# A change to a kernel

A Trainium2 kernel in Tile. Each change is traced through the code before it is run; then its result is given, and at the end why.

## The inputs

From the reference program:

~~~python
D_MODEL = 1024
BATCH = 1
SEQ = 512
DEPTH = 2
GRID_W = 64
CTX_LEN = 256
N_MIXERS = 3
N_MOD = 9
D_FF = 2816
MACARON_W = 0.5
NORM_EPS = 1e-6
NEG_INF = -1e9
DA_HEADS = 8
DA_HEAD_DIM = 64
DA_Q_BLOCK = 128
ROPE_BASE = 10000.0
ROPE_PAIRS = DA_HEAD_DIM // 4
NA_HEADS = 16
NA_HEAD_DIM = D_MODEL // NA_HEADS
NA_ROWS = 8
NA_COLS = 16
RW_HEAD = 64
RW_HEADS = D_MODEL // RW_HEAD
RW_DECAY_LORA = 64
RW_AAA_LORA = 64
RW_GATE_LORA = 160
RW_LN_EPS = 64e-5
kernel_name = 'hybrid_diffattn_natten_rwkv7_dit'
_drawn_inputs = setup_inputs
def setup_inputs(seed: int = 0) -> dict:
    key = jax.random.key(seed)
    ks = iter(jax.random.split(key, 48))
    f32 = jnp.float32
    D, F = D_MODEL, D_FF
    n_a, n_b, n_c = [len(range(m, DEPTH, N_MIXERS)) for m in range(N_MIXERS)]
    def nrm(shape, scale):
        return jax.random.normal(next(ks), shape, f32) * scale
    def gain(shape):
        return 1.0 + nrm(shape, 0.05)
    return {
        'x': nrm((BATCH, SEQ, D), 1.0),
        'c': nrm((BATCH, D), 1.0),
        'ctx': nrm((BATCH, CTX_LEN, D), 1.0),
        'c_ctx': nrm((D,), 1.0),
        'ada_w': nrm((DEPTH, D, N_MOD * D), 0.5 * D ** -0.5),
        'ada_b': nrm((DEPTH, N_MOD * D), 0.02),
        'norm_g': gain((DEPTH, 6, D)),
        'ffn_w_in': nrm((DEPTH, 2, D, 2 * F), D ** -0.5),
        'ffn_w_out': nrm((DEPTH, 2, F, D), F ** -0.5),
        'da_w_in': nrm((n_a, D, 3 * D), D ** -0.5),
        'da_w_out': nrm((n_a, D, D), D ** -0.5),
        'da_lambda': nrm((n_a, 4, DA_HEAD_DIM), 0.1),
        'da_subln_g': gain((n_a, 2 * DA_HEAD_DIM)),
        'na_w_in': nrm((n_b, D, 3 * D), D ** -0.5),
        'na_w_out': nrm((n_b, D, D), D ** -0.5),
        'na_rpb': nrm((n_b, NA_HEADS, 2 * NA_ROWS - 1, 2 * NA_COLS - 1), 0.2),
        'rw_mu': jax.random.uniform(next(ks), (n_c, 6, D), f32),
        'rw_w_in': nrm((n_c, D, 3 * D), D ** -0.5),
        'rw_w_out': nrm((n_c, D, D), D ** -0.5),
        'rw_w0': jax.random.uniform(next(ks), (n_c, 2, D), f32, -6.0, -1.0),
        'rw_w1': nrm((n_c, 2, D, RW_DECAY_LORA), D ** -0.5),
        'rw_w2': nrm((n_c, 2, RW_DECAY_LORA, D), 0.1 * RW_DECAY_LORA ** -0.5),
        'rw_a0': nrm((n_c, 2, D), 0.1),
        'rw_a1': nrm((n_c, 2, D, RW_AAA_LORA), D ** -0.5),
        'rw_a2': nrm((n_c, 2, RW_AAA_LORA, D), RW_AAA_LORA ** -0.5),
        'rw_g1': nrm((n_c, D, RW_GATE_LORA), D ** -0.5),
        'rw_g2': nrm((n_c, RW_GATE_LORA, D), RW_GATE_LORA ** -0.5),
        'rw_k_k': 0.85 + nrm((n_c, D), 0.05),
        'rw_k_a': gain((n_c, D)),
        'rw_r_k': nrm((n_c, RW_HEADS, RW_HEAD), 0.1),
        'rw_ln_g': gain((n_c, D)),
        'rw_ln_b': nrm((n_c, D), 0.02),
    }
def setup_inputs(seed=0):
    import zlib
    import numpy as np
    out = dict(_drawn_inputs(seed))
    spreads = {}
    factors = {'da_subln_g': 3.453, 'na_rpb': 5.283}
    for name, (base, spread) in spreads.items():
        noise = np.random.default_rng([zlib.crc32(name.encode()), seed]).standard_normal(out[name].shape)
        drawn = base * np.exp(spread * noise) if base else spread * noise
        out[name] = __import__('jax').numpy.asarray(drawn.astype(out[name].dtype))
    for name, factor in factors.items():
        out[name] = (out[name] * factor).astype(out[name].dtype)
    return out
~~~

## The kernel

This version passes the check below. Parts that the changes do not touch are left out, as marked.

~~~python
import math
from contextlib import ExitStack
import concourse.bass as bass
import concourse.tile as tile
from concourse import mybir
from concourse.masks import make_identity
from concourse._compat import with_exitstack
STAGE = 0
F32 = mybir.dt.float32
F32R = mybir.dt.float32r
BF16 = mybir.dt.bfloat16
AF = mybir.ActivationFunctionType
# ... lines 13 to 16 left out
P = 128
D = 1024
KC = D // P
DFF = 2816
NF = DFF // P
NCTX = 256
NLAT = 512
NTOK = NCTX + NLAT
NT = NTOK // P
EPS = 1e-6
# ... lines 27 to 32 stand in the diff
PAT1 = "qqVkkkVV"
PROG0 = "SF1F2b"
PROG1 = "SF1F2b"
MODLAG = 3
W1 = 4
W2 = 2
PASSES = ((0, 0), (0, 1), (1, 0))
@with_exitstack
def kernel_body(
    ctx: ExitStack,
# ... lines 43 to 51 left out
    da_w_out: bass.AP,
# ... lines 53 to 55 left out
    na_w_out: bass.AP,
# ... lines 57 to 60 left out
):
    nc = tc.nc
    const = ctx.enter_context(tc.tile_pool(name="const", bufs=1))
    wpool = ctx.enter_context(tc.tile_pool(name="wpool", bufs=3))
    upool = ctx.enter_context(tc.tile_pool(name="upool", bufs=1))
    psg = ctx.enter_context(tc.tile_pool(name="psg", bufs=2, space=PSUM))
    psy = ctx.enter_context(tc.tile_pool(name="psy", bufs=3, space=PSUM))
    dram = ctx.enter_context(tc.tile_pool(name="dram", bufs=1, space=DRAM))
# ... lines 69 to 77 left out
    pick32 = pick.bitcast(F32)
    nc.vector.memset(pick32, 0.0)
    nc.vector.memset(pick32[:, 0, 0:1], 1.0)
    nc.vector.memset(pick32[:, 1, 1:2], 1.0)
    sel = const.tile([4, 2, P], F32R, name="sel")
    for j in range(2):
        nc.vector.tensor_tensor(
# ... lines 85 to 92 stand in the diff
    pdr = [[dram.tile([P, 2, 384], F32, name=f"pr{i}_{g}") for g in range(EARLY)] for i in range(2)]
    mdram = [[dram.tile([2, D], F32, name=f"md{l}_{m}") for m in range(9)] for l in range(2)]
    def psum_g(name):
        return psg.tile([P, 512], F32, tag="g", name=name)
    def psum_y(name):
        return psy.tile([P, 2 * 512], F32, tag="y", name=name)
    def wraw(shape, name):
        return wpool.tile(shape, F32, tag="raw", name=name)
    def split(src, shape, name, dst=None):
        if dst is None:
            hi = wpool.tile(shape, F32R, tag="whi", name=name + "h")
            lo = wpool.tile(shape, F32R, tag="wlo", name=name + "l")
        else:
            hi, lo = dst
        nc.scalar.copy(hi, src)
        nc.vector.tensor_tensor(out=lo, in0=src, in1=hi.bitcast(F32), op=ALU.subtract)
        return hi, lo
    def mm3(ps, lhs, rhs, first=True, last=True):
        for n, (i, j) in enumerate(PASSES):
            nc.tensor.matmul(ps, lhsT=lhs[i], rhs=rhs[j], start=first and n == 0, stop=last and n == 2)
    svec = const.tile([P, 2 * KC], F32, name="svec")
# ... lines 114 to 116 left out
    s4 = const.tile([P, 2, 4, KC], F32R, name="s4")
    nc.vector.memset(s4.bitcast(F32), 0.0)
    split(s2, None, "", (s4[:, 0, 0:2, :], s4[:, 0, 2:4, :]))
    nc.scalar.copy(s4[:, 1, 0:2, :], s2)
    finished = set()
    g_index = {0: 0, 1: 0, 2: 1, 3: 2, 4: 2, 5: 3, 6: 4, 7: 4, 8: 5}
    def mod_combine(m, sb, ps, gg):
        nc.vector.tensor_tensor(out=sb, in0=ps, in1=sb, op=ALU.add)
# ... lines 125 to 137 left out
    def mods_direct(pool, l, m, scratch):
# ... lines 139 to 160 left out
        hl = split(sb, [4, D], f"mh{l}{m}")
# ... lines 162 to 170 left out
    def mods_steps(pool, l, m, both):
        for hf in range(2):
# ... lines 173 to 188 left out
            hl = []
# ... lines 190 to 202 left out
            ops = [(j, x) for j, pr in enumerate(hl) for x in pr]
# ... lines 204 to 209 left out
    def rows_for(pool, l, m, kinds, tag, rows):
        for j in kinds:
            if (tag, j) not in rows:
                r = pool.tile([P, D], F32, tag=f"{tag}0" if j == 0 else "R1", name=f"{tag}{j}_{l}{m}")
                nc.sync.dma_start(r, mdram[l][m][j].partition_broadcast(P))
                rows[tag, j] = r
    def kind(t):
        return 1 if t < 2 else 0
    def rstd_of(pool, src, junk, name):
        ss = pool.tile([P, 1], F32, tag="ss", name=name + "s", bufs=4)
        nc.scalar.activation(junk, src, AF.Square, scale=1.0 / 32.0, accum_out=ss)
        r = pool.tile([P, 1], F32, tag="rs", name=name + "r", bufs=4)
        nc.gpsimd.tensor_scalar(r, ss, 1.0, EPS, ALU.mult, ALU.add)
        nc.gpsimd.tensor_tensor(out=r, in0=r, in1=mhalf, op=ALU.pow)
        return r
# ... lines 225 to 236 left out
    def to_sums(pool, t, first, un, ps, sums, name):
        tt, sub, add = nc.vector.tensor_tensor, ALU.subtract, ALU.add
# ... lines 239 to 246 left out
        ta = pool.tile([P, 2, 4, P], F32, tag="R1", name=name + "ta")
        tb = pool.tile([P, 2, 4, P], F32, tag="R1", name=name + "tb")
# ... lines 249 to 268 left out
    def u_rows(pool, tiles, hs, uns, rows, pss, name, sums=None, rs=None):
# ... lines 270 to 286 left out
    def load_h(pool, t, src, name):
        h = pool.tile([P, D], F32, tag="h", name=name)
        nc.sync.dma_start(h, src)
        return h
    class Work:
        def __init__(self):
            self.gens = []
        def add(self, g):
            self.gens.append(g)
        def step(self, n=1):
            for _ in range(n):
                while self.gens:
                    try:
                        next(self.gens[0])
                        break
                    except StopIteration:
                        self.gens.pop(0)
        def until(self, done):
            while self.gens and not done <= finished:
                self.step()
        def drain(self):
            while self.gens:
                self.step()
# ... lines 310 to 318 left out
    late = []
    def late_step(n=1):
        for _ in range(n):
            while late:
                if next(late[0], "end") == "end":
                    late.pop(0)
                else:
                    break
# ... lines 327 to 332 left out
    class FirstGemm:
        def __init__(self, pool, l, j, sets, name, early=EARLY):
            self.pool, self.nm, self.w = pool, name, ffn_w_in[l, j]
            self.t1, self.t2 = sets[0][0], sets[1][0]
            self.n = len(sets[0]) * P
            self.slot = (2 * l + j) % 2
            self.early = early
            self.items = [("E", g, 0) for g in range(early)]
            for g in range(NF // 2):
                self.items += [("R" if g < early else "F", g, x) for x in (0, 1)]
            self.raws, self.ops, self.preps = {}, {}, {}
            self.sums = None
        def load(self, i):
            if i >= len(self.items) or i in self.raws:
                return
            kind_, g, x = self.items[i]
            nm = f"{self.nm}r{i}"
            if kind_ == "E":
                r = wraw([P, 2, KC, P], nm)
                for x in range(2):
                    c = x * DFF + g * 256
                    nc.sync.dma_start(r[:, x], self.w[:, c : c + P].rearrange("(k p) n -> p k n", p=P))
            else:
                r = wraw([P, KC, 256], nm)
                c = x * DFF + g * 256
                nc.sync.dma_start(r, self.w[:, c : c + 256].rearrange("(k p) n -> p k n", p=P))
            self.raws[i] = r
        def prep(self, i):
            kind_, g, x = self.items[i]
            self.load(i)
            r, pool, nm = self.raws[i], self.pool, f"{self.nm}{i}"
            ops = self.ops[i] = {}
            if kind_ == "E":
                for x in range(2):
                    ops[x] = split(r[:, x], [P, KC, P], f"{nm}s{x}")
                    yield
                return
            a12, a21, a22 = r[:, 4:8, 0:P], r[:, 0:4, P:256], r[:, 4:8, P:256]
            a11 = r[:, 0:4, 0:P]
            s12 = pool.tile([P, 2, 4, P], F32, tag="s12", name=nm + "s12")
            s34 = pool.tile([P, 2, 4, P], F32, tag="s34", name=nm + "s34")
            tt = nc.gpsimd.tensor_tensor
            tt(out=s12[:, 0], in0=a21, in1=a22, op=ALU.add)
            tt(out=s12[:, 1], in0=s12[:, 0], in1=a11, op=ALU.subtract)
            tt(out=s34[:, 0], in0=a11, in1=a21, op=ALU.subtract)
            tt(out=s34[:, 1], in0=a12, in1=s12[:, 1], op=ALU.subtract)
            yield
            if kind_ == "F":
                ops["A1"] = split(r[:, :, 0:P], [P, KC, P], nm + "a1")
            else:
                ops["p1"] = pool.tile([P, self.n], F32, tag="p1", name=nm + "p")
                nc.sync.dma_start(ops["p1"], pdr[self.slot][g][:, x, 0 : self.n])
            yield
            ops["S12"] = split(s12, [P, 2, 4, P], nm + "b")
            yield
            ops["S34"] = split(s34, [P, 2, 4, P], nm + "c")
            yield
            ops["A22"] = [pool.tile([P, 4, P], F32R, tag="a22" + y, name=nm + "d" + y) for y in "hl"]
            split(a22, None, "", ops["A22"])
            yield
# ... lines 393 to 398 left out
        def start(self):
            self.load(0)
            self.load(1)
            self.step(0)
# ... lines 403 to 419 left out
            sa = [pool.tile([P, 384], F32, tag="hf", name=f"{nm}s{x}")[:, 0:n] for x in range(2)]
# ... lines 421 to 431 left out
        def group(self, i, kind_, g, x, work):
# ... lines 433 to 437 left out
            add = lambda out, a, b: nc.vector.tensor_tensor(out=out, in0=a, in1=b, op=ALU.add)
# ... lines 439 to 455 left out
            else:
                add(u2, Y, o["p1"])
            nx()
            work.step(1)
            ZW = psum_y(nm + "Z")
# ... lines 461 to 463 left out
            add(c[1][:, 0:n], u2, Z)
            add(c[1][:, n:], c[1][:, 0:n], W)
            add(u2, u2, W)
            nx()
            work.step(1)
            Z = psum_g(nm + "Z2")[:, 0:n]
            self.prod(Z, o["A22"], self.cols(self.t2, 0))
            add(c[1][:, 0:n], c[1][:, 0:n], Z)
# ... lines 472 to 475 left out
            W = psum_g(nm + "W2")[:, 0:n]
# ... lines 477 to 479 left out
            add(c[0][:, n:], u2, W)
# ... lines 481 to 483 left out
            else:
                nc.vector.tensor_tensor(out=sa[:, 0, f0:], in0=sa[:, 0, f0:], in1=c[0][:, f0:], op=ALU.mult)
                c0 = self.t1 * P
                nc.sync.dma_start(hdr[self.slot][2 * g][:, c0 + f0 : c0 + 2 * n], sa[:, 0, f0:])
                nc.sync.dma_start(hdr[self.slot][2 * g + 1][:, c0 : c0 + 2 * n], sa[:, 1, :])
            work.step(1)
        def run(self, more, work):
# ... lines 491 to 496 stand in the diff
                if kind_ == "E":
                    self.early_pair(i, g)
                    continue
                if late or pool.kind != "mid":
                    while late:
                        late_step()
                    pool.overlay("mid")
                    self.sums = more[1]
                self.group(i, kind_, g, x, work)
            pool.overlay("post")
    def second_gemm(pool, src, w_out, sets, nk, name, l, m_gate, nxt, more, work, rate, load_src, h_in=False):
        pend = {}
        rows = {}
        wcache = {}
        raws = {}
# ... lines 512 to 515 left out
        for si, tiles in enumerate(sets):
            order = list(range(nk)) if si % 2 == 0 else list(range(nk))[::-1]
            plan += [(si, b, bi) for bi, b in enumerate(blocks_of(order))]
        seq = [(si, k) for si, b, _ in plan for k in b]
        def load_w(q):
            if q >= len(seq):
                return
            si, k = seq[q]
            if (si, k // 2) in raws:
                return
            if si == 1 and k >= nk - ST:
                return
            ro = wraw([P, 2, D], f"{name}o{si}{k}")
            k0 = k // 2 * 256
            nc.sync.dma_start(ro, w_out[k0 : k0 + 256, :].rearrange("(j p) n -> p j n", p=P))
            raws[si, k // 2] = ro
        hraw = {}
        def load_o(q):
            if q >= len(seq) or q in hraw:
                return
            si, k = seq[q]
            n = len(sets[si]) * P
            c0 = sets[si][0] * P
            h = pool.tile([P, 384], F32, tag="hf", name=f"{name}h{si}{k}")
            nc.sync.dma_start(h[:, 0:n], src[k][:, c0 : c0 + n])
            hraw[q] = h
        def prep(q):
            si, k = seq[q]
            n = len(sets[si]) * P
            load_w(q)
            load_o(q)
            if si == 1 and k >= nk - ST:
                wo = wcache[k]
            else:
                wo = wcache[k] = split(raws[si, k // 2][:, k % 2, :], [P, D], f"{name}w{si}{k}")
            hh = [pool.tile([P, 384], F32R, tag="h" + y, name=f"{name}h{y}{si}{k}") for y in "hl"]
            split(hraw[q][:, 0:n], None, "", [y[:, 0:n] for y in hh])
            load_w(q + 2)
            load_o(q + 1)
            load_o(q + 2)
            pend[si, k] = (hh, wo)
        q = 0
        for _ in plan[0][1]:
            prep(q)
            q += 1
        ys, hs = {}, {}
        after = None
        for pi, (si, b, bi) in enumerate(plan):
            tiles = sets[si]
            last = pi + 1 == len(plan) or plan[pi + 1][0] != si
# ... lines 566 to 570 left out
            elif nxt is not None and nxt[1] != 3:
                after = FirstGemm(pool, nxt[0], nxt[1] // 6, more[0], f"f{nxt[0]}{nxt[1] // 6}")
                after.start()
            if bi == nk // 4:
                for t in tiles:
                    hs[t] = load_h(pool, t, load_src(t), f"{name}i{t}")
            if last:
                need = {(l, m_gate)} | ({nxt, (nxt[0], nxt[1] + 1)} if nxt is not None else set())
                work.until(need)
                kinds = sorted({kind(t) for t in tiles})
                rows_for(pool, l, m_gate, kinds, "G", rows)
            st = []
            for n, t in enumerate(tiles):
                if bi == 0:
                    ys[t] = psum_y(f"{name}y{t}")
                for k in b:
                    hT, w = pend[si, k]
                    for hf in range(2):
                        c = slice(hf * 512, hf * 512 + 512)
                        for p_, (i, j) in enumerate(PASSES):
                            nc.tensor.matmul(
                                ys[t][:, c], lhsT=hT[i][:, n * P : (n + 1) * P], rhs=w[j][:, c],
                                start=bi == 0 and k == b[0] and p_ == 0, stop=last and k == b[-1] and p_ == 2,
                            )
                if last:
                    yn = pool.tile([P, D], F32, tag="yn", name=f"{name}n{t}")
                    st.append((yn, rstd_of(pool, ys[t], yn, f"{name}y{t}"), t))
                    if n:
                        gate(st[n - 1], ys, rows)
            if last:
                gate(st[-1], ys, rows)
                g = rest(pool, tiles, ys, hs, [x[0] for x in st], l, nxt, rows, more, si, final, name, kinds)
                if final and (nxt is None or nxt[1] == 3):
                    for _ in g:
                        pass
                else:
                    late.append(g)
            else:
# ... lines 609 to 614 stand in the diff
    def rest(pool, tiles, ys, hs, yns, l, nxt, rows, more, si, final, name, kinds):
        rs = []
        if nxt is not None:
            rows_for(pool, nxt[0], nxt[1] + 1, kinds, "A", rows)
            rows_for(pool, nxt[0], nxt[1], kinds, "B", rows)
        for n, t in enumerate(tiles):
            nc.vector.tensor_tensor(out=hs[t], in0=hs[t], in1=yns[n], op=ALU.add)
            if nxt is None:
                dst = out[(t - 2) * P : (t - 1) * P, :] if STAGE == 0 else out[t * P : (t + 1) * P, :]
                nc.sync.dma_start(dst, hs[t])
            else:
                nc.sync.dma_start(hdram[t], hs[t])
                if n == 0:
                    rs.append(rstd_of(pool, hs[t], yns[n], f"{name}_{t}"))
# ... lines 629 to 634 stand in the diff
            yield from u_rows(pool, tiles, [hs[t] for t in tiles], yns, rows, pss, name, sums, rs)
    def raw_cols(w, c0, nm):
        r = wraw([P, KC, 256], nm)
        nc.sync.dma_start(r, w[:, c0 : c0 + 256].rearrange("(k p) n -> p k n", p=P))
        return r
    def v_steps(pool, w, p2, nm, got):
        raw = raw_cols(w, 2 * D + p2 * 256, f"{nm}rv{p2}")
        parts = [split(raw[:, 4 * q : 4 * q + 4, :], [P, 4, 256], f"{nm}wv{p2}{q}") for q in range(2)]
        vh = pool.tile([P, NT, 256], F32R, tag="vh", name=f"{nm}vh{p2}", bufs=2)
        vl = pool.tile([P, NT, 256], F32R, tag="vl", name=f"{nm}vl{p2}", bufs=2)
        got["v"] = (vh, vl)
        for tt in range(NT // 2):
            ps = psum_g(f"{nm}pv{p2}{tt}").rearrange("p (j n) -> p j n", j=2)
            for e in range(2):
                t = 2 * tt + e
                cols = slice(t * P, (t + 1) * P)
                for k in range(KC):
                    mm3(
                        ps[:, e, :], (uhi[:, k, cols], ulo[:, k, cols]),
                        [x[:, k % 4, :] for x in parts[k // 4]], k == 0, k == KC - 1,
# ... lines 655 to 657 left out
            d = slice(2 * tt, 2 * tt + 2)
            nc.scalar.copy(vh[:, d, :], ps)
            nc.vector.tensor_tensor(out=vl[:, d, :], in0=ps, in1=vh[:, d, :].bitcast(F32), op=ALU.subtract)
            yield
    def project(wp, lo, n, nm, evac):
        ps = psum_g(nm)
        for k in range(KC):
            mm3(ps[:, 0:n], [x[:, k, :] for x in wp], (uhi[:, k, lo : lo + n], ulo[:, k, lo : lo + n]), k == 0, k == KC - 1)
            if n > 256 and k == KC // 2 - 1:
# ... lines 667 to 669 left out
    def pump(gen, n):
        for _ in range(n):
            if next(gen, "end") == "end":
                return
    def stacked(pool, got, x, c0, name):
        hi, lo = got[x]
        st = pool.tile([P, 2, NTOK], F32R, tag=f"{x}st", name=name, bufs=2)
        for j in range(2):
            rows = slice(64 * j, 64 * j + 64)
            nc.sync.dma_start(st.bitcast(F32)[0:64, j, c0:], hi.bitcast(F32)[rows, c0:])
            nc.sync.dma_start(st.bitcast(F32)[64:128, j, c0:], (lo if x == "q" else hi).bitcast(F32)[rows, c0:])
        got[x + "st"] = st
    def score_mm(ps, got, j, qc, kc):
# ... lines 683 to 689 stand in the diff
                if u % 2 == 1 and u < 7:
                    v = vs((u + 1) // 2)
                g = qk(u)
                for x in pattern:
                    src = v if x == "V" else g
                    if next(src, "end") != "end":
                        yield u
                for src in [g] + ([v] if u % 2 == 0 else []):
                    for _ in src:
                        yield u
                yield -u
# ... lines 701 to 706 stand in the diff
                    return
                if x < 0:
                    ready[0] = -x
                n -= x > 0
        g, v = qk(0), vs(0)
        for x in pattern:
            next(v if x == "V" else g, None)
        pump(v, 99)
        pump(g, 99)
        hist = [iter(())] * 4
        def act(op, sl, st_=None):
            if op in "123":
                pump(hist[int(op) - 1], 1)
            elif op in "abc":
# ... lines 721 to 728 stand in the diff
                        made_ = values(u, sl, *scores(u, sl))
                    elif op == "F":
                        if n:
                            fill(1)
# ... lines 733 to 744 stand in the diff
        gsub = const.tile([P, 1], F32, name="gsub")
        nc.sync.dma_start(gsub, da_subln.rearrange("(p o) -> p o", o=1))
        nc.vector.tensor_scalar(gsub, gsub, 1.0 - LAM_INIT, None, ALU.mult)
        lv = pool.tile([P, 4, 64], F32, name="lv", bufs=1)
        nc.sync.dma_start(lv, da_lambda.rearrange("a d -> (a d)").partition_broadcast(P).rearrange("p (a d) -> p a d", a=4))
        lp = pool.tile([P, 2, 64], F32, name="lp", bufs=1)
        lv2 = lv.rearrange("p (b c) d -> p b c d", c=2)
        nc.vector.tensor_tensor(out=lp, in0=lv2[:, :, 0, :], in1=lv2[:, :, 1, :], op=ALU.mult)
        ls = pool.tile([P, 2], F32, name="ls", bufs=1)
# ... lines 754 to 758 left out
        nc.vector.tensor_scalar(lam[:, 1:2], lam[:, 1:2], -LAM_INIT, None, ALU.add)
        def roped(wp, scale, u, x, got):
            nm = f"da{x}{u}"
            hi = pool.tile([P, NTOK], F32R, tag=f"{x}h", name=nm + "h", bufs=1 if x == "k" else 2)
            lo = pool.tile([P, NTOK], F32R, tag=f"{x}l", name=nm + "l", bufs=1 if x == "q" else 2)
            got[x] = (hi, lo)
            def plain(ps):
                c = slice(0, NCTX)
                nc.scalar.activation(hi[:, c], ps, AF.Copy, scale=scale)
                nc.vector.scalar_tensor_tensor(lo[:, c], ps, scale, hi[:, c].bitcast(F32), ALU.mult, ALU.subtract)
            def rotated(ps):
                c = slice(NCTX, NTOK)
                raw = pool.tile([P, NLAT], F32, tag="rp", name=nm + "r", bufs=3)
                nc.scalar.activation(raw, ps, AF.Copy, scale=scale)
                sw = pool.tile([P, NLAT], F32, tag="rp", name=nm + "s", bufs=3)
# ... lines 774 to 776 left out
                nc.vector.tensor_tensor(out=raw, in0=raw, in1=sw, op=ALU.add)
# ... lines 778 to 781 left out
        raws = {}
        made = [dict() for _ in range(8)]
        def qk(u):
# ... lines 785 to 791 left out
        def vs(p2):
            yield from v_steps(pool, w, p2, "da", made[2 * p2])
            made[2 * p2 + 1]["v"] = made[2 * p2]["v"]
        def scores(u, sl):
            nm = f"da{u}{sl}"
            tiles = (0, 1) if sl == 0 else (sl + 1,)
# ... lines 798 to 824 left out
        def values(u, sl, ps, p):
            qp = (sl + 1) // 2
            nkt = 2 if sl == 0 else 6
            if sl in (0, 1, 3):
                made[u]["pt"] = [
                    pool.tile([P, 6, 256], F32R, tag=f"pt{x}", name=f"pt{x}{u}{qp}", bufs=2) for x in range(2)
                ]
            pt = made[u]["pt"]
            for i in range(len(p)):
# ... lines 834 to 838 left out
                nc.scalar.copy(d[0], tp)
# ... lines 840 to 843 left out
            if qp == 0:
                made[u]["sq"] = pool.tile([P, NTOK], F32, tag="sq", name=f"sq{u}", bufs=1)
                made[u]["oo"] = pool.tile([P, NTOK], F32, tag="oo", name=f"oo{u}", bufs=1)
            sq, oo = made[u]["sq"], made[u]["oo"]
            vc = slice((u % 2) * P, (u % 2 + 1) * P)
            av = psum_g(f"av{u}{qp}")[:, 0:256]
            for kt in range(nkt):
                mm3(av, [x[:, kt, vc] for x in made[u]["v"]], [x[:, kt, :] for x in pt], kt == 0, kt == nkt - 1)
            cols = slice(qp * 256, (qp + 1) * 256)
            nc.scalar.activation(sq[:, cols], av, AF.Square)
            nc.scalar.activation(oo[:, cols], av, AF.Copy, scale=gsub)
            if qp < 2:
                return
            yield
            for c in (slice(0, 512), slice(512, 768)):
                ms = psum_g(f"ms{u}{c.start}")[:, 0 : c.stop - c.start]
                nc.tensor.matmul(ms, lhsT=meanmat, rhs=sq[:, c], start=True, stop=True)
# ... lines 861 to 869 stand in the diff
        first = (0, 0, 1, 2)
        count = (2, 3, 3, 2)
        masks = (0, 2, 2, 5)
        cover = ((0, 256), (0, 384), (128, 384), (256, 256))
        def plain(wp, scale, u, x, regions, got):
            nm = f"na{x}{u}"
            hi = pool.tile([P, NTOK], F32R, tag=f"{x}h", name=nm + "h", bufs=1 if x == "k" else 2)
            lo = pool.tile([P, NTOK], F32R, tag=f"{x}l", name=nm + "l", bufs=1 if x == "q" else 2)
            got[x] = (hi, lo)
            for (c0, n) in regions:
                c = slice(c0, c0 + n)
# ... lines 881 to 883 left out
                yield from project(wp, c0, n, nm + f"p{c0}", evac)
            stacked(pool, got, x, regions[0][0], nm + "st")
        raws = {}
        made = [dict() for _ in range(8)]
        def qk(u):
            e = u % 2
            if e == 0:
                for n, x in enumerate("qk"):
                    raws[x] = raw_cols(w, n * D + u * P, f"nar{x}{u}")
            for x, scale, regions in (("q", 0.125, [(NCTX, NLAT)]), ("k", 1.0, [(0, NCTX), (NCTX, NLAT)])):
                wp = split(raws[x][:, :, e * P : (e + 1) * P], [P, KC, P], f"naw{x}{u}")
                yield from plain(wp, scale, u, x, regions, made[u])
        def vs(p2):
            yield from v_steps(pool, w, p2, "na", made[2 * p2])
            made[2 * p2 + 1]["v"] = made[2 * p2]["v"]
        def bias_of(head):
            bp = pool.tile([P, 265], F32, tag="bp", name=f"bp{head}", bufs=2)
            nc.sync.dma_start(bp, rpb_pad[head])
            bias = pool.tile([P, 7, P], F32, tag="bias", name=f"bias{head}", bufs=2)
# ... lines 903 to 910 left out
        def scores(u, sl):
# ... lines 912 to 936 left out
        def values(u, sl, ps, e):
            j, b = divmod(sl, 4)
            head = 2 * u + j
            if b == 0:
                made[u]["pt"] = [
                    pool.tile([P, 6, NLAT], F32R, tag=f"npt{x}", name=f"npt{x}{head}", bufs=1) for x in range(2)
                ]
            pt = made[u]["pt"]
            qo = slice(b * P, (b + 1) * P)
# ... lines 946 to 949 left out
            for g0, gn, key in ((0, nb, 2 + first[b]), (nb, 2, 0)):
                d = [x[:, key : key + gn, qo] for x in pt]
                nc.scalar.copy(d[0], tp[:, g0 : g0 + gn, :])
# ... lines 953 to 956 left out
            vc = slice((u % 2) * P, (u % 2 + 1) * P)
            av = psum_g(f"nav{head}")
            for kt in range(6):
                c0, n = (0, NLAT) if kt < 2 else cover[kt - 2]
                mm3(av[:, c0 : c0 + n], [x[:, kt, vc] for x in made[u]["v"]],
                    [x[:, kt, c0 : c0 + n] for x in pt], kt == 0, kt == 5)
            if j == 0:
                made[u]["oo"] = pool.tile([P, NLAT], F32, tag="oo", name=f"oo{u}", bufs=2)
# ... lines 965 to 972 stand in the diff
            work.add(mods_steps(pool, l, m, both))
    class Main:
        PERM = (
            ("f", (("hf", 2), ("hh", 3), ("hl", 3), ("p1", 2), ("s12", 1), ("s34", 1), ("a22h", 1), ("a22l", 1))),
            ("a", (("acc0", 1), ("acc1", 1), ("araw", 3), ("ahi", 1), ("alo", 1))),
            ("t", (("Th", 1), ("Tl", 1))),
        )
        OVER = {
            "post": (("h", 3), ("yn", 3), ("G0", 1), ("A0", 1), ("B0", 1), ("R1", 2), ("ss", 4), ("rs", 4)),
            "mid": (("sa", 2), ("c0", 1), ("c1", 1), ("u2", 2)),
        }
        def __init__(self, name):
            self.name, self.n, self.stack, self.kind = name, 0, ExitStack(), None
        def __enter__(self):
            self.stack.__enter__()
            self.homes = {}
            for suffix, tags in self.PERM:
                p = self.stack.enter_context(tc.tile_pool(name=self.name + suffix, bufs=1, reuse_waits="tile"))
                self.homes.update({t: (p, b) for t, b in tags})
            self.top = None
            self.overlay("post")
            return self
        def overlay(self, kind_):
            if self.kind == kind_:
                return
            if self.top is not None:
                self.top.__exit__(None, None, None)
            self.top = ExitStack()
            self.top.__enter__()
            self.n += 1
            p = self.top.enter_context(tc.tile_pool(name=f"{self.name}o{self.n}", bufs=1, reuse_waits="tile"))
            self.kind = kind_
            self.over = {t: (p, b) for t, b in self.OVER[kind_]}
        def __exit__(self, *a):
            self.top.__exit__(None, None, None)
            self.stack.__exit__(*a)
# ... lines 1009 to 1014 stand in the diff
        first.run(mine, work)
# ... lines 1016 to 1025 stand in the diff
    def hin_of(t):
        return hin[t * P : (t + 1) * P, :]
    stage = STAGE or 6
    with Main("m0") as mp:
        scratch = mp.tile([P, 4608], F32R, tag="Th", name="scratch").bitcast(F32)
        first = full[0]
        hs = [load_h(mp, t, hin_of(t), f"in{t}") for t in first]
        gb, ga = mods_direct(mp, 0, 0, scratch), mods_direct(mp, 0, 1, scratch)
        next(gb)
        next(ga)
# ... lines 1036 to 1041 stand in the diff
        more[1] = sums_for(mp, full, "in")
        def second():
            hs = [load_h(mp, t, hin_of(t), f"in{t}") for t in full[1]]
            uns = [mp.tile([P, D], F32, tag="yn", name=f"un{t}") for t in full[1]]
            yield
            yield from u_rows(mp, full[1], hs, uns, rows, [psum_y(f"iny{t}") for t in full[1]], "in", more[1])
        late.append(second())
        mods(mp, 0, (2, 3, 4, 5, 6, 7))
# ... lines 1050 to 1060 stand in the diff
                m2 = [full, None]
                g = ffn(mp, 0, 1, full, g, more, nxt_(3, (1, 0)), m2, work)
                work.drain()
            if stage > 3:
                mods(mp, 1, (2, 3, 4, 5, 6, 7))
# ... lines 1066 to 1076 stand in the diff
                    nc.sync.dma_start(out[t * P : (t + 1) * P, :], h)
            if stage > 5:
                mods(mp, 1, (8,), both=False)
                ffn(mp, 1, 1, lat, g, more, None, None, work)
                work.drain()
def kernel(**inputs):
    import numpy as np
# ... lines 1084 to 1087 left out
    lat = x.reshape(8, 4, 16, D).transpose(1, 0, 2, 3).reshape(NLAT, D)
    hin = np.concatenate([ctx.reshape(NCTX, D), lat], axis=0)
    cvec = np.concatenate(
        [np.asarray(inputs["c"]).reshape(KC, P).T, np.asarray(inputs["c_ctx"]).reshape(KC, P).T], axis=1
# ... lines 1092 to 1096 left out
    part = np.arange(P) % 64
    pos = np.where((part // 32 == 0)[:, None], row[None, :], col[None, :]).astype(f32)
    ang = (pos * freq[part % 16].astype(f32)[:, None]).astype(f32)
    sign = np.where(part % 32 < 16, -1.0, 1.0)[:, None]
    rope = np.stack([np.cos(ang), np.sin(ang) * sign], axis=1).astype(f32)
    qci = np.arange(P) % 16
    neg = np.zeros((P, 7, P), f32)
    for m, (b, dl) in enumerate(((0, 0), (0, 1), (1, -1), (1, 0), (1, 1), (3, -1), (3, 0))):
        qc = 16 * b + qci
        kc = 16 * (b + dl) + qci
        st = np.clip(qc - 8, 0, 48)
        inside = (kc[None, :] >= st[:, None]) & (kc[None, :] < st[:, None] + 16)
# ... lines 1109 to 1122 left out
    args = [
        nc.dram_tensor(k, a.shape, mybir.dt.from_np(a.dtype), kind="ExternalInput").ap() for k, a in arrays.items()
    ]
    n_out = NTOK if STAGE else NLAT
    args.append(nc.dram_tensor("out_0", (n_out, D), F32, kind="ExternalOutput").ap())
# ... lines 1128 to 1136 left out
~~~

## The check

Each version is built for the chip and then run in the instruction-level simulator with its race detector on. The run must end, and the outputs must be finite and agree with the reference within bounds. A version can fail by a data race, a semaphore race, a deadlock, NaN or inf, wrong values, a read of memory that it has not written, or a refusal by the build. The simulator fills memory that was never written with NaN and refuses most reads of bytes that still belong to an earlier tile. Tile gives a tile its slot at its first write; tiles of one tag take their slots in the order in which the code first writes them, while other ready work may be reordered; a deadlock over slots is found when the kernel is built.

## Change 1, to the kernel above

~~~diff
--- before.py
+++ after.py
@@ -27,6 +27,7 @@
 LAM_INIT = 0.8 - 0.6 * math.exp(-0.3 * 0)
 SWAP16 = [i ^ 16 for i in range(32)]
 EARLY = 6
+LATE = 5
 R0 = (2, 2, 2, 2, 1)
 R1 = (1,) * 8
 PAT0 = "qqqVkkkVV"
@@ -85,8 +86,11 @@
             out=sel[:, j, :], in0=ident[0:4, j : j + 1].to_broadcast([4, P]),
             in1=ident[0:4, j + 2 : j + 3].to_broadcast([4, P]), op=ALU.add,
         )
-    uhi = upool.tile([P, KC, NTOK], F32R, name="uhi")
-    ulo = upool.tile([P, KC, NTOK], F32R, name="ulo")
+    uhi = ulo = None
+    def new_u(name):
+        nonlocal uhi, ulo
+        uhi = upool.tile([P, KC, NTOK], F32R, tag="uhi", name=name + "uh")
+        ulo = upool.tile([P, KC, NTOK], F32R, tag="ulo", name=name + "ul")
     hdram = [dram.tile([P, D], F32, name=f"hd{t}") for t in range(NT)]
     odram = [dram.tile([P, NTOK], F32, name=f"od{u}") for u in range(KC)]
     hdr = [[dram.tile([P, NTOK], F32, name=f"hr{i}_{f}") for f in range(NF)] for i in range(2)]
@@ -491,6 +495,8 @@
             pool = self.pool
             self.load(0)
             self.step(0, 9)
+            while len(late) > 1:
+                late_step()
             for i, (kind_, g, x) in enumerate(self.items):
                 self.load(i + 1)
                 self.load(i + 2)
@@ -609,6 +615,136 @@
                 late_step(3 if nk == KC else 1)
                 work.step(rate)
         return after
+    HELD = 6
+    def out_ahead(l, w_out, sets, done):
+        tiles = sets[0]
+        n = len(tiles) * P
+        c0, c1 = tiles[0] * P, sets[1][0] * P
+        nm = f"oa{l}"
+        spare = upool.tile([P, KC * NTOK], F32, tag="ulo", name=nm + "p")
+        part = spare[:, 0 : len(tiles) * D].rearrange("p (t d) -> p t d", d=D)
+        stage = spare[:, 3 * D : 3 * D + (HELD + 2) * n].rearrange("p (u n) -> p u n", n=n)
+        done["part"] = part
+        for u in range(HELD):
+            nc.sync.dma_start(stage[:, u], odram[u][:, c0 : c0 + n])
+        for u in range(2):
+            nc.sync.dma_start(stage[:, HELD + u], odram[u][:, c1 : c1 + n])
+        raws = []
+        for q in range(HELD // 2):
+            raws.append(wraw([P, 2, D], f"{nm}r{q}"))
+            nc.sync.dma_start(raws[q], w_out[q * 256 : q * 256 + 256, :].rearrange("(j p) n -> p j n", p=P))
+        yield 9
+        o = upool.tile([P, 2, HELD + 2, n], F32R, tag="uhi", name=nm + "o")
+        done["next"] = [[o[:, x, HELD + u] for x in range(2)] for u in range(2)]
+        for q in range(HELD // 2 + 1):
+            z = slice(2 * q, 2 * q + 2)
+            split(stage[:, z], None, "", (o[:, 0, z], o[:, 1, z]))
+            yield 9
+        for hf in range(2):
+            c = slice(hf * 512, hf * 512 + 512)
+            ws = [split(r[:, :, c], [P, 2, 512], f"{nm}w{hf}{q}") for q, r in enumerate(raws)]
+            for i in range(len(tiles)):
+                ps = psum_g(f"{nm}g{hf}{i}")
+                for u in range(HELD):
+                    w = [x[:, u % 2] for x in ws[u // 2]]
+                    mm3(ps, [o[:, x, u, i * P : (i + 1) * P] for x in range(2)], w, u == 0, u == HELD - 1)
+                    if u == HELD // 2 - 1:
+                        yield 9
+                nc.scalar.copy(part[:, i, c], ps)
+                yield 9
+    def outproj(pool, l, w_out, sets, nxt, more, ahead):
+        part = ahead["part"]
+        name = f"o{l}"
+        n = len(sets[0]) * P
+        seq = [(1, 0), (1, 1), (1, 2), (0, 6), (0, 7), (1, 6), (1, 7), (1, 3), (1, 4), (1, 5)]
+        raws, oraw, wcache, ops, rows, hs = {}, {}, {}, {}, {}, {}
+        def load(q):
+            if q >= len(seq) or q in oraw:
+                return
+            si, k = seq[q]
+            if k // 2 not in raws:
+                raws[k // 2] = wraw([P, 2, D], f"{name}r{k}")
+                nc.sync.dma_start(
+                    raws[k // 2], w_out[k // 2 * 256 : k // 2 * 256 + 256, :].rearrange("(j p) n -> p j n", p=P)
+                )
+            oraw[q] = None
+            if q < 2:
+                return
+            oraw[q] = pool.tile([P, 384], F32, tag="hf", name=f"{name}h{q}")[:, 0:n]
+            nc.sync.dma_start(oraw[q], odram[k][:, sets[si][0] * P : sets[si][0] * P + n])
+        def prep(q):
+            if q >= len(seq):
+                return
+            si, k = seq[q]
+            load(q)
+            if k not in wcache:
+                wcache[k] = split(raws[k // 2][:, k % 2, :], [P, D], f"{name}w{k}")
+            if q < 2:
+                hh = ahead["next"][q]
+            else:
+                hh = [pool.tile([P, 384], F32R, tag="h" + y, name=f"{name}h{y}{q}")[:, 0:n] for y in "hl"]
+                split(oraw[q], None, "", hh)
+            load(q + 1)
+            load(q + 2)
+            ops[q] = (hh, wcache[k])
+        def finish(si, ys):
+            tiles = sets[si]
+            kinds = sorted({kind(t) for t in tiles})
+            rows_for(pool, l, 5, kinds, "G", rows)
+            st = []
+            for t in tiles:
+                yn = pool.tile([P, D], F32, tag="yn", name=f"{name}n{t}")
+                st.append((yn, rstd_of(pool, ys[t], yn, f"{name}y{t}"), t))
+                if len(st) > 1:
+                    gate(st[-2], ys, rows)
+            gate(st[-1], ys, rows)
+            late.append(
+                rest(pool, tiles, ys, hs, [x[0] for x in st], l, nxt, rows, more, si, si == 1, name, kinds)
+            )
+        def mm(ps, q, i, c, first, last):
+            hh, w = ops[q]
+            mm3(ps, [x[:, i * P : (i + 1) * P] for x in hh], [x[:, c] for x in w], first, last)
+        halves = (slice(0, 512), slice(512, 1024))
+        ys = {t: psum_y(f"{name}y{t}") for t in sets[1]}
+        after = None
+        prep(0)
+        q = 0
+        while q < len(seq):
+            si, k = seq[q]
+            if si == 0:
+                prep(q + 1)
+                for i, t in enumerate(sets[0]):
+                    hs[t] = load_h(pool, t, hdram[t], f"{name}i{t}")
+                for i, t in enumerate(sets[0]):
+                    for c in halves:
+                        ps = psum_g(f"{name}g{t}{c.start}")
+                        mm(ps, q, i, c, True, False)
+                        mm(ps, q + 1, i, c, False, True)
+                        nc.vector.tensor_tensor(out=part[:, i, c], in0=ps, in1=part[:, i, c], op=ALU.add)
+                prep(q + 2)
+                finish(0, {t: part[:, i] for i, t in enumerate(sets[0])})
+                q += 2
+                continue
+            if q == len(seq) - 2:
+                prep(q + 1)
+                for t in sets[1]:
+                    hs[t] = load_h(pool, t, hdram[t], f"{name}i{t}")
+                if nxt is not None:
+                    after = FirstGemm(pool, nxt[0], nxt[1] // 6, more[0], f"f{nxt[0]}{nxt[1] // 6}")
+                    after.start()
+                for i, t in enumerate(sets[1]):
+                    for z in (q, q + 1):
+                        for c in halves:
+                            mm(ys[t][:, c], z, i, c, False, z == q + 1)
+                finish(1, ys)
+                break
+            prep(q + 1)
+            for i, t in enumerate(sets[1]):
+                for c in halves:
+                    mm(ys[t][:, c], q, i, c, q == 0, False)
+            late_step(LATE)
+            q += 1
+        return after
     def gate(st, ys, rows):
         yn, r, t = st
         nc.vector.scalar_tensor_tensor(yn, ys[t], r, rows["G", kind(t)], ALU.mult, ALU.mult)
@@ -629,6 +765,8 @@
             yield
         if nxt is not None:
             sums = None
+            if si == 0:
+                new_u(name)
             if nxt[1] != 3 and si == 1:
                 sums = more[1] = sums_for(pool, more[0], name)
             pss = [ys[t] for t in tiles] if final else [None] * len(tiles)
@@ -683,7 +821,7 @@
         rows = slice(64 * j, 64 * j + 64)
         nc.tensor.matmul(ps, lhsT=got["qst"][:, j, qc], rhs=got["kst"][:, j, kc], start=True, stop=False)
         nc.tensor.matmul(ps, lhsT=got["q"][0][rows, qc], rhs=got["k"][1][rows, kc], start=False, stop=True)
-    def attend(nslot, qk, vs, scores, values, rate, pattern, prog):
+    def attend(nslot, qk, vs, scores, values, rate, pattern, prog, ahead):
         def stream():
             v = iter(())
             for u in range(1, 8):
@@ -701,6 +839,7 @@
         filler = stream()
         ready = [0]
         def fill(n, need=0):
+            nonlocal filler
             while n > 0 or ready[0] < need:
                 x = next(filler, None)
                 if x is None:
@@ -721,8 +860,14 @@
                 pump(hist["abc".index(op)], 9)
         for u in range(8):
             fill(0, u)
+            if u == 7:
+                for _ in filler:
+                    pass
+                filler = ahead
             for sl in range(nslot):
                 n = rate[sl]
+                if u == 7:
+                    n += 1
                 made_ = None
                 for op in prog:
                     if op == "S":
@@ -733,12 +878,15 @@
                             n -= 1
                     else:
                         act(op, sl)
+                fill(n)
                 hist = [made_] + hist[:3]
         for n in range(3):
             for op in "123abc":
+                fill(1)
                 act(op, 0)
             hist = [iter(())] + hist[:3]
-    def diff_attention(pool):
+        fill(99)
+    def diff_attention(pool, ahead):
         w = da_w_in
         cs = pool.tile([P, 2, NLAT], F32, name="rope", bufs=1)
         nc.sync.dma_start(cs, rope_cs)
@@ -861,9 +1009,9 @@
                 nc.scalar.activation(sq[:, c], ms, AF.Ln, bias=epsc)
             nc.scalar.activation(sq, sq, AF.Exp, scale=-0.5)
             nc.vector.tensor_tensor(out=oo, in0=oo, in1=sq, op=ALU.mult)
-            nc.sync.dma_start(odram[u], oo)
-        attend(5, qk, vs, scores, values, R0, PAT0, PROG0)
-    def neighbourhood(pool):
+            (nc.scalar if u == 7 else nc.sync).dma_start(odram[u], oo)
+        attend(5, qk, vs, scores, values, R0, PAT0, PROG0, ahead)
+    def neighbourhood(pool, ahead):
         w = na_w_in
         neg = pool.tile([P, 7, P], F32, name="nneg", bufs=1)
         nc.sync.dma_start(neg, na_neg)
@@ -965,8 +1113,8 @@
             rows = slice(64 * j, 64 * j + 64)
             nc.scalar.copy(made[u]["oo"][rows, :], av[rows, :])
             if j == 1:
-                nc.sync.dma_start(odram[u][:, NCTX:NTOK], made[u]["oo"])
-        attend(8, qk, vs, scores, values, R1, PAT1, PROG1)
+                (nc.scalar if u == 7 else nc.sync).dma_start(odram[u][:, NCTX:NTOK], made[u]["oo"])
+        attend(8, qk, vs, scores, values, R1, PAT1, PROG1, ahead)
     work = Work()
     def mods(pool, l, ms, both=True):
         for m in ms:
@@ -1009,6 +1157,20 @@
         def tile(self, shape, dt, tag=None, name=None, bufs=None):
             p, b = self.homes.get(tag) or self.over[tag]
             return p.tile(shape, dt, tag=tag, name=name, bufs=b)
+    class Attention:
+        FIRST = {"rp": 0, "bp": 0, "qh": 1, "ql": 1, "kh": 1, "kl": 1}
+        def __init__(self, name):
+            self.name, self.stack = name, ExitStack()
+        def __enter__(self):
+            self.stack.__enter__()
+            self.pools = [
+                self.stack.enter_context(tc.tile_pool(name=self.name + x, bufs=2, reuse_waits="tile")) for x in "rqv"
+            ]
+            return self
+        def __exit__(self, *a):
+            self.stack.__exit__(*a)
+        def tile(self, shape, dt, tag=None, **k):
+            return self.pools[self.FIRST.get(tag, 2)].tile(shape, dt, **({"tag": tag} if tag else {}), **k)
     full = ((0, 1, 2), (3, 4, 5))
     lat = ((2, 3), (4, 5))
     def ffn(pool, l, j, sets, first, mine, nxt, more, work, src=None):
@@ -1016,10 +1178,6 @@
         return second_gemm(
             pool, hdr[first.slot], ffn_w_out[l, j], sets, NF, f"f{l}{j}", l, 6 * j + 2, nxt, more, work, W2,
             src or (lambda t: hdram[t]),
-        )
-    def outproj(pool, l, w_out, sets, nxt, more):
-        return second_gemm(
-            pool, odram, w_out, sets, KC, f"o{l}", l, 5, nxt, more, Work(), 0, lambda t: hdram[t],
         )
     def nxt_(st, x):
         return x if stage > st else None
@@ -1036,6 +1194,7 @@
         rows = {("B", j): r for j, r in next(gb).items()}
         rows.update({("A", j): r for j, r in next(ga).items()})
         uns = [mp.tile([P, D], F32, tag="yn", name=f"un{t}") for t in first]
+        new_u("in")
         for _ in u_rows(mp, first, hs, uns, rows, [psum_y(f"iny{t}") for t in first], "in"):
             pass
         more = [full, None]
@@ -1050,11 +1209,12 @@
         ffn(mp, 0, 0, full, FirstGemm(mp, 0, 0, full, "f00"), more, nxt_(1, (0, 3)), None, work, hin_of)
         work.drain()
     if stage > 1:
-        with tc.tile_pool(name="at0", bufs=2, reuse_waits="tile") as ap:
-            diff_attention(ap)
+        with Attention("at0") as ap:
+            done = {}
+            diff_attention(ap, out_ahead(0, da_w_out, full, done))
         with Main("m1") as mp:
             more = [full, None]
-            g = outproj(mp, 0, da_w_out, full, nxt_(2, (0, 6)), more)
+            g = outproj(mp, 0, da_w_out, full, nxt_(2, (0, 6)), more, done)
             if stage > 2:
                 mods(mp, 0, (8,))
                 mods(mp, 1, (0, 1))
@@ -1066,11 +1226,12 @@
                 ffn(mp, 1, 0, full, g, m2, nxt_(4, (1, 3)), None, work)
                 work.drain()
     if stage > 4:
-        with tc.tile_pool(name="at1", bufs=2, reuse_waits="tile") as ap:
-            neighbourhood(ap)
+        with Attention("at1") as ap:
+            done = {}
+            neighbourhood(ap, out_ahead(1, na_w_out, lat, done))
         with Main("m2") as mp:
             more = [lat, None]
-            g = outproj(mp, 1, na_w_out, lat, nxt_(5, (1, 6)), more)
+            g = outproj(mp, 1, na_w_out, lat, nxt_(5, (1, 6)), more, done)
             if stage == 5:
                 for t in range(2):
                     h = load_h(mp, t, hdram[t], f"fin{t}")
~~~

### Trace

1. Hunks in order.
 - `LATE = 5`: steps of queued work per round.
 - `new_u`: `uhi`/`ulo` become per-use tiles of tags "uhi"/"ulo", one slot each.
 - `FirstGemm.run`: drains `late` down to one generator.
 - `out_ahead`: tiles `spare` (tag ulo) and `o` (tag uhi), three "raw" tiles, whi/wlo pairs, psum_g.
 - `outproj`: own loop over `seq`, tags hf, hh, hl, h, yn, and psum_y for set 1.
 - `rest`: `new_u` at `si == 0`.
 - `attend`: filler swapped for `ahead` at u=7, plus extra `fill` calls.
 - The last `odram` store moves to the ACT queue.
 - `Attention`: three pools in place of one. The old `outproj` is removed and the callers pass `done`.

2. Sizes. `spare` is 8·768·4 = 24576 bytes. `part` takes elements 0..3072, and `stage` runs from 3072 to 3072 + 8·384 = 6144, exactly the end. For `lat`, n=256: part is 2048 elements and stage ends at 5120. `o` is 2·8·384·4 = 24576 bytes, equal to the old `uhi`. A `[P, 2, 512]` split is 4 KiB, the size of `[P, KC, P]`. No growth in upool or wpool.

3. Is `ahead` entered before its `odram` sources are stored? It starts at u=7. `hist` delays values by at most three slots, and u=6 has five slots (eight in layer 1), so the store of `odram[5]` is traced during u=6. `odram[0]` and `[1]` are older. Layer 1 writes only columns 256..768, and it reads from c0=256 and c1=512. Covered.

4. Is the old `uhi` still to be read when `o` or `spare` takes the slot? `fill(0, 7)` runs until the stream yields -7, then `for _ in filler: pass` empties it. `stream` is the only caller of later `qk` and `vs`, so every projection is traced first. The stage DMAs wait on those matmuls, and the `stacked` DMAs of u=7 stand before them. No cycle there.

5. Yields of `ahead`: 1 + 4 + 2·3·2 = 17, each 9, so `n -= x > 0` counts one. `fill` only reads `attend`'s `filler`, so it sees the swap. Slots at u=7 have n=3,3,3,3,2, and the `fill(1)` calls after them take the rest before the pools close. Both `done` entries exist before `outproj`.

6. PSUM in `ahead`: one psum_g is held across the middle yield, leaving the other for `av` and `ms`. Each of those is filled, evacuated and let go with no printed yield while held, and slots come from a free pool. How `tp` is allocated is left out. The groups use whole 512-column banks, with start at u=0 and stop at u=5. That meets the Trainium skill's PSUM rule that a second group must not clear the bits of one still open in the same bank.

7. whi/wlo in `ahead`: three pairs per half with three slots. Those of hf=1 wait for the hf=0 matmuls, already traced. The three raws stay until the hf=1 splits, and `outproj` loads after them.

8. `outproj` by hand.
 - Raw tiles come as k//2 = 0, 1, 3, 2. The fourth is made in `prep(6)`, after raw 0's last split in `prep(1)`.
 - Weight pairs come as k = 0,1,2,6,7,3,4,5. At q=2 k6 takes k0's slot, and at q=3 k7 takes k1's. At q=6 k3 takes k2's (6 and 7 live). At q=7 k4 takes k6's, last used at q=5. At q=8 k5 takes k7's.
 - `after.start()` then takes a pair while k4 and k5 are live, and k3 is spent. Even a further split would only wait for matmuls that do not depend on it.
 - hf: `prep(q)` splits q before loading q+2, so two are live. hh/hl: three slots; `prep(5)` follows the matmuls of 3 and 4.

9. Sums. Set 0 gets k=0..5 from `part` and k=6,7 by `tensor_tensor(... in0=ps, in1=part ...)`: one PSUM input and one SBUF input, legal on VectorE. Set 1 gets 0,1,2,6,7,3,4,5, all eight once. `start` occurs only at q=0 for each bank of `ys`, and `stop` at q=9. `next[0]` and `next[1]` hold `odram[0]` and `[1]` at columns c1, matching (1,0) and (1,1).

10. PSUM total: set 1 holds three two-bank tiles and psum_g has two banks, eight in all. `rest` for si=0 has `final` false, so `pss` is `[None]` and no third kind is needed. For set 0, `ys` is `part[:, i]`, a plain fp32 SBUF slice for the activation and the gate.

11. When does a new `uhi`/`ulo` overwrite `o` or `part`? `finish(0)` traces every gate read of `part` before queueing `rest`, and `next` is last read at q=1. `rest` for set 0 is first in `late`, so `new_u` precedes the new writes. Set 1's `rest` is behind it and shares those tiles. In `second_gemm`, the previous `FirstGemm` has been fully traced. Each later reader evaluates `uhi` by name, after the rebinding.

12. Does `rest(0)` finish before set 1 needs h (3), yn (3) and rs (4)? Rounds q=5,6,7 give 15 steps. The yields inside `u_rows` are left out. The old loop loaded h at `bi == nk // 4`, after about six steps at rate 3 (five with nk=22 at rate 1), so 15 is the larger allowance. If some remained, `while len(late) > 1` finishes it before an early pair reads `uhi`. A slot cycle would need `rest(0)` to claim rs or yn after `finish(1)`; its rs tiles come in its opening per-tile loop. Not wholly provable from the printed lines.

13. Fresh `uhi` with `lat`: columns 0..256 stay unwritten in the tile made by outproj 1. Would a read meet NaN? `self.t1` is 2 and `self.n` is 256, so set 0 uses 256..512 and set 1 uses 512..768. `cols` itself is left out. Attention in both layers follows `full` sets, which write all 768.

14. `Attention.tile` without a tag passes `name` and `bufs` but no `tag`. Would untagged tiles share a slot? `hdram` is made in a comprehension with `name=` only, so the name likely serves as the tag and separates them. Tag sizes are unchanged by the split, and the v pool takes the rest.

15. The ACT-queue store is a plain HWDGE copy from SBUF to DRAM, which the DMA page permits from ACT. Its order against the read of `odram[7]` comes from the tracked DRAM tile, through a semaphore, not queue order.

16. Weighing: no fault was established. The riskiest new access is the reuse of the single ulo slot holding `part`, closed by `finish(0, ...)` tracing the gates before `rest` reaches `new_u(name)`. Residual risk lies in the unseen yield counts of `u_rows` and a slot deadlock from them. The forecast is a pass.

Verdict before the run: it passes the check (chance of passing: 82 in 100).

### Result

The version passed the check.

## Why change 1 passed

A near version read memory that it had not written, or went out of bounds:

~~~text
RuntimeError: Attempt to read data for sbuf tensor o0uh_9741 (id: 1361) accessed memory that's potentially conflicting with
  - oa0o_9112 (line 635, id: 1273)
~~~

From that version to this one:

~~~diff
--- before.py
+++ after.py
@@ -28,5 +28,5 @@
 SWAP16 = [i ^ 16 for i in range(32)]
 EARLY = 6
-LATE = 4
+LATE = 5
 R0 = (2, 2, 2, 2, 1)
 R1 = (1,) * 8
@@ -496,4 +496,6 @@
             self.load(0)
             self.step(0, 9)
+            while len(late) > 1:
+                late_step()
             for i, (kind_, g, x) in enumerate(self.items):
                 self.load(i + 1)
~~~

The weakest place is the hand-over from `outproj(0)` to the next `FirstGemm`. `finish(0, ...)` only queues `rest`. That generator calls `new_u(name)`, which makes `o0uh`, the next tile of the one-slot tag that `oa0o` holds. `u_rows` then fills it, and its first write takes the slot. After `finish(0)`, only q=5, 6 and 7 call `late_step(LATE)`. At `LATE = 4` that is 12 steps, at 5 it is 15.

In the near version, the early items of `FirstGemm.run` could start with set 0's `rest` unfinished, because the drain under `if late or pool.kind != "mid"` comes after the `continue` of the "E" items. The message shows a read of `o0uh` over bytes still belonging to `oa0o`: the new tile was read where it had not been written. The reader is likely an early pair's matmul; the message does not name it, and `early_pair` is left out.

Here `while len(late) > 1: late_step()` stands before the first "E" item. `late` then holds at most set 1's generator, so set 0's columns of `uhi` and `ulo` are traced first. Whether either edit alone suffices was not run. The deciding rule, refusing a read of a new tile's unwritten bytes that another tile held, comes from the message. The order comes from the code.

On a chip. No chip run of this version is shown, and a pass in the simulator leaves that open.

The trace in hindsight. The forecast was right. Step 12 decided it: it counted 15 steps and named `while len(late) > 1` as finishing set 0 before an early pair reads `uhi`. Step 16 ranked the `part` slot as riskiest instead; the near run failed on unwritten bytes of the new `uhi`.

Step 12 is false in "its rs tiles come in its opening per-tile loop": that loop makes one, under `if n == 0`. The others are not in printed lines, likely in `u_rows`.

The pass settles step 12's doubt about a slot cycle, step 13's unseen `cols`, and step 6's unseen `tp`. Step 12 also rested on the left-out yields of `u_rows` and on `blocks_of`.

To carry over. When a queued generator both rebinds a shared tile and fills it, count its remaining steps up to the first reader, and find the drain that runs before that reader rather than after the early items.
